# A change to a kernel

A Trainium2 kernel in Tile. Each change is traced through the code before it is run; then its result is given, and at the end why.

## The inputs

From the reference program:

~~~python
D_MODEL = 1024
BATCH = 1
SEQ = 512
DEPTH = 2
GRID_W = 64
CTX_LEN = 256
SSD_HEAD_DIM = 64
SSD_INNER = D_MODEL
SSD_HEADS = SSD_INNER // SSD_HEAD_DIM
SSD_GROUPS = 4
SSD_STATE = 128
SSD_GN = SSD_GROUPS * SSD_STATE
SSD_CONV_W = 5
SSD_CONV_DIM = SSD_INNER + 2 * SSD_GN
SSD_CHUNK = 128
NA_HEAD_DIM = 64
NA_WIDTH = D_MODEL // 2
NA_HEADS = NA_WIDTH // NA_HEAD_DIM
NA_WIN_ROWS = 8
NA_WIN_COLS = 16
DIFF_SUB_DIM = 64
DIFF_HEADS = D_MODEL // (2 * DIFF_SUB_DIM)
Q_BLOCK = 128
ROPE_BASE = 10000.0
D_FF = ((8 * D_MODEL // 3 + 255) // 256) * 256
FFN_CONV_W = 3
ALPHA = (2.0 * DEPTH) ** 0.25
BETA = (8.0 * DEPTH) ** -0.25
LN_EPS = 1e-5
RMS_EPS = 1e-5
N_EVEN = (DEPTH + 1) // 2
N_ODD = DEPTH // 2
HYB_SPLITS = [SSD_INNER, SSD_INNER + SSD_CONV_DIM, SSD_INNER + SSD_CONV_DIM + 2 * SSD_HEADS, SSD_INNER + SSD_CONV_DIM + 2 * SSD_HEADS + NA_WIDTH, SSD_INNER + SSD_CONV_DIM + 2 * SSD_HEADS + 2 * NA_WIDTH]
HYB_OUT = SSD_INNER + NA_WIDTH
~~~

The reference program's inputs, by name, type and shape:

~~~text
x: float32 [1, 512, 1024]
c: float32 [1, 1024]
ctx: float32 [1, 256, 1024]
c_ctx: float32 [1024]
ada_w: float32 [2, 1024, 6144]
ada_b: float32 [2, 6144]
ln1_g: float32 [2, 1024]
ln1_b: float32 [2, 1024]
ln2_g: float32 [2, 1024]
ln2_b: float32 [2, 1024]
ffn_w_up: float32 [2, 1024, 5632]
ffn_conv_w: float32 [2, 3, 5632]
ffn_conv_b: float32 [2, 5632]
ffn_w_down: float32 [2, 2816, 1024]
hyb_w_in: float32 [1, 1024, 4640]
ssd_conv_w: float32 [1, 5, 2048]
ssd_conv_b: float32 [1, 2048]
ssd_a_log: float32 [1, 2, 16]
ssd_dt_bias: float32 [1, 2, 16]
ssd_d: float32 [1, 2, 16]
ssd_norm_w: float32 [1, 1024]
na_rpb: float32 [1, 8, 15, 31]
hyb_w_out: float32 [1, 1536, 1024]
diff_w_in: float32 [1, 1024, 3072]
diff_lambda: float32 [1, 4, 64]
diff_subln_w: float32 [1, 128]
diff_w_out: float32 [1, 1024, 1024]
~~~

## The kernel

This version passes the check below. Parts that the changes do not touch are left out, as marked.

~~~python
import math
from contextlib import ExitStack
from itertools import chain
import numpy as np
import concourse.bass as bass
import concourse.tile as tile
from concourse import mybir
F32 = mybir.dt.float32
F32R = mybir.dt.float32r
I32 = mybir.dt.int32
AF = mybir.ActivationFunctionType
OP = mybir.AluOpType
AX = mybir.AxisListType.X
PSUM = bass.MemoryType.PSUM
DRAM = bass.MemoryType.DRAM
RIGHT = "right"
D = 1024
NX = 512
NCX = 256
NT = NX + NCX
KC = 8
GW = 64
D_FF = 2816
NF = D_FF // 128
H = 16
NEG = -1.0e30
ALPHA = (2.0 * 2) ** 0.25
LN_EPS = 1e-5
RMS_EPS = 1e-5
LAM_INIT = 0.8 - 0.6 * math.exp(-0.3 * 1)
CB_CHUNKS = [(0, 64), (64, 128), (192, 128), (320, 128), (448, 64)]
NA_BLOCKS = [((0, 1), 0), ((1, 2), 64), ((2, 3), 192), ((3, 4), 256)]
NA_COLS = [(0, 512), (0, 512), (0, 512), (64, 448)]
EARLY_AT = (0, 0, 1)
E_AHEAD = (0, 1, 1, 2)
ADA_LATER = 100
W_POOL = ((8, 9, 10, 11), (4, 6, 8))
D_POOL = (0, 1)
DO_POOL = (0, 1)
OB_POOL = (2, 4)
ENGS = (
# ... lines 42 to 45 left out
class Ring:
    def __init__(self, *seq):
        self.seq, self.n = list(seq), 0
    def tile(self, shape, dtype, name, tag):
        pool, tag = self.seq[self.n % len(self.seq)]
        self.n += 1
        return pool.tile(shape, dtype, name=name, tag=tag)
def emit(tc, T):
# ... lines 54 to 56 left out
    def bcast(name, off, n, parts=128):
        t = T[name]
        return bass.AP(tensor=t.tensor, offset=t.offset + off, ap=[[0, parts], [1, n]])
    cst = enter(tc.tile_pool(name="cst", bufs=1))
    end = enter(tc.tile_pool(name="end", bufs=1, side=RIGHT))
    for pool, n in ((cst, 16), (end, 24)):
        nc.gpsimd.memset(pool.tile([128, n], F32, name="pad"), 0.0)
    blk = enter(tc.tile_pool(name="blk", bufs=18))
    rawp = enter(tc.tile_pool(name="rawp", bufs=2))
    arp = enter(tc.tile_pool(name="arp", bufs=2))
    wf = enter(tc.tile_pool(name="wf", bufs=8))
    drp = enter(tc.tile_pool(name="drp", bufs=1, space=DRAM))
    pm2 = enter(tc.tile_pool(name="pm2", bufs=2, space=PSUM))
    MM = [(pm2, "mm")] * 2
    pmm = Ring(*MM)
    def behind(later, earlier):
        tc.add_manual_dep(later.ins, earlier.ins.name,
                          mybir.DependencyInfo(mybir.DependencyClass.NoSync, mybir.DependencyReason.DATA), reason="issue order")
    class Pe:
        chain, prev = False, None
        def _do(self, f, *a, **k):
            i = f(*a, **k)
            if self.chain:
                if self.prev is not None:
                    behind(i, self.prev)
                self.prev = i
            return i
        def matmul(self, *a, **k):
            return self._do(nc.tensor.matmul, *a, **k)
        def transpose(self, *a, **k):
            return self._do(nc.tensor.transpose, *a, **k)
    pe = Pe()
    def load_c(name, shape, eng=None):
        t = cst.tile(shape, F32, name="c_" + name)
        (eng or nc.gpsimd).dma_start(t, T[name])
        return t
    cond0 = load_c("cond", [128, KC, 2], nc.sync)
    cond = cst.tile([128, KC, 32], F32, name="condp")
# ... lines 95 to 98 left out
    Arow = cst.tile([128, 32], F32, name="Arow")
    nc.scalar.dma_start(Arow, bcast("a_log", 0, 32))
    dtb = cst.tile([128, 32], F32, name="dtb")
    nc.scalar.dma_start(dtb, bcast("dt_bias", 0, 32))
    dsk = cst.tile([128, 2, 16], F32, name="dsk")
# ... lines 104 to 106 left out
    def conds(l, w):
        return 1 if l == 1 and w > 1 else 2
    scrM = drp.tile([2, 6, 2, 4, 2, 128], F32, name="scrM")
    W = (wf, "w")
    wring = [W]
    wcount = [0]
    def wchunk(src, shape, gate=None, eng=None, rows=None, rp=None):
        n = int(np.prod(shape))
        wp, tag = wring[wcount[0] % len(wring)]
        wcount[0] += 1
        if tag == "fact":
            hi, lo = (wp.tile([128, 2, NT], F32R, name=q, tag=tag, bufs=4).rearrange("p a b -> p (a b)") for q in ("whi", "wlo"))
        else:
            hi = wp.tile([128, 1024], F32R, name="whi", tag=tag)
            lo = wp.tile([128, 1024], F32R, name="wlo", tag=tag)
        raw = (rp or rawp).tile([128, 1024], F32, name="raw", tag="st" if rp else "raw")
        nc.sync.dma_start(raw[:, :n], src)
        if rows is not None:
            r3, h3, l3 = (t[:, :n].rearrange("p (a b) -> p a b", a=shape[0]) for t in (raw, hi, lo))
            for i in range(shape[0]):
                ri = rows[:, i:i + 1]
                nc.scalar.activation(h3[:, i], r3[:, i], AF.Copy, scale=ri)
                nc.vector.scalar_tensor_tensor(l3[:, i], r3[:, i], ri, h3[:, i].bitcast(F32), op0=OP.mult, op1=OP.subtract)
            return h3, l3
        if gate is not None:
            nc.gpsimd.tensor_tensor(raw, raw, gate, op=OP.mult)
        nc.scalar.activation(hi[:, :n], raw[:, :n], AF.Copy)
        (eng or nc.vector).tensor_tensor(lo[:, :n], raw[:, :n], hi[:, :n].bitcast(F32), op=OP.subtract)
        return [t[:, :n].rearrange("p (a b) -> p a b", a=shape[0]) for t in (hi, lo)]
    def wrows(src, n, shape, eng=None):
        m = shape[0] * shape[1]
        return [wchunk(src[:, m * i:m * i + m], shape, None, eng) for i in range(n)]
    def by_kc(w, n):
        return lambda kc, wi: w[kc // n][wi][:, kc % n]
    def ada_steps(l, w, h, pool, tag):
        ps = pool.tile([128, 512], F32, name="adaps", tag=tag)
        src = T["ada_w"][l].rearrange("(k p) c -> p k c", p=128)
        for k2 in range(0, KC, 2):
            raw = arp.tile([128, 2, 512], F32, name="araw", tag="ar")
            nc.sync.dma_start(raw, src[:, k2:k2 + 2, 1024 * w + 512 * h:1024 * w + 512 * h + 512])
            pr = tc.cur_priority
            tc.cur_priority = pr + 300
            for i in range(2):
                for j in range(4):
                    nc.tensor.matmul(ps[32 * j:32 * j + 32, 0:128], cond[:, k2 + i, :], raw[:, i, 128 * j:128 * j + 128],
                                     start=(k2 + i == 0), stop=(k2 + i == KC - 1))
            tc.cur_priority = pr
            if k2 < KC - 2:
                yield
        AB = raw[:, 0, 0:128]
        nc.scalar.copy(AB, ps[:, 0:128])
        if (l, w) not in modT:
            modT[l, w] = cst.tile([128, 2, KC], F32, name=f"mod{l}{w}")
        m = modT[l, w][:, :, 4 * h:4 * h + 4]
        for j in range(4):
            nc.sync.dma_start(scrM[l, w, h, j], AB[32 * j:32 * j + 2])
        for s in range(2):
            nc.sync.dma_start(m[:, s], scrM[l, w, h, :, s].rearrange("j p -> p j"))
        yield
    def ada_dve(l, w, h, accp, pool, pstag, **atag):
        ns = conds(l, w)
        acc = accp.tile([128, 2, 512], F32, name="acc", **atag)
        src = T["ada_w"][l].rearrange("(k p) c -> p k c", p=128)
        for k2 in range(0, KC, 2):
            raw = arp.tile([128, 2, 512], F32, name="araw", tag="ar")
            nc.sync.dma_start(raw, src[:, k2:k2 + 2, 1024 * w + 512 * h:1024 * w + 512 * h + 512])
            pr = tc.cur_priority
            tc.cur_priority = pr + ADA_LATER
            for i in range(2):
                for s in range(ns):
                    cs = cond[:, k2 + i, s:s + 1]
                    if k2 + i == 0:
                        nc.vector.tensor_scalar(acc[:, s], raw[:, i], cs, None, op0=OP.mult)
                    else:
                        nc.vector.scalar_tensor_tensor(acc[:, s], raw[:, i], cs, acc[:, s], op0=OP.mult, op1=OP.add)
            tc.cur_priority = pr
            yield
        ps = pool.tile([128, 512], F32, name="adaps", tag=pstag)
        for j in range(4):
            nc.tensor.matmul(ps[32 * j:32 * j + 32, 0:128 * ns].rearrange("p (s c) -> p s c", s=ns), ones[:, 0:32],
                             acc[:, 0:ns, 128 * j:128 * j + 128], start=True, stop=True)
        AB = raw[:, 0, 0:128 * ns]
        nc.scalar.copy(AB, ps[:, 0:128 * ns])
        if (l, w) not in modT:
            modT[l, w] = cst.tile([128, ns, KC], F32, name=f"mod{l}{w}")
        for j in range(4):
            nc.sync.dma_start(scrM[l, w, h, j, 0:ns], AB[32 * j:32 * j + 1].rearrange("p (s c) -> p s c", s=ns))
        for s in range(ns):
            nc.sync.dma_start(modT[l, w][:, s, 4 * h:4 * h + 4], scrM[l, w, h, :, s].rearrange("j p -> p j"))
    def ada(l, w, h):
        for _ in ada_steps(l, w, h, pmm, "mm"):
            pass
    def ada_first(w, q, pool):
        ps = pna.tile([128, 512], F32, name="adaps", tag="na")
        src = T["ada_w"][0].rearrange("(k p) c -> p k c", p=128)
        for k4 in range(0, KC, 4):
            raw = pool.tile([128, 4, 256], F32, name="araw", tag="st")
            nc.sync.dma_start(raw, src[:, k4:k4 + 4, 1024 * w + 256 * q:1024 * w + 256 * q + 256])
            for i in range(4):
                for j in range(4):
                    nc.tensor.matmul(ps[32 * j:32 * j + 32, 0:64], cond[:, k4 + i, :], raw[:, i, 64 * j:64 * j + 64],
                                     start=(k4 + i == 0), stop=(k4 + i == KC - 1))
        AB = raw[:, 0, 0:64]
        nc.scalar.copy(AB, ps[:, 0:64])
        if (0, w) not in modT:
            modT[0, w] = cst.tile([128, 2, KC], F32, name=f"mod0{w}")
        m = modT[0, w][:, :, 2 * q:2 * q + 2]
        nc.tensor.transpose(ps[0:64, 128:256], AB, ident)
        for r in range(2):
            nc.vector.tensor_copy(m[64 * r:64 * r + 64], ps[0:64, 128 + 32 * r:256].rearrange("p (j x) -> p x j", x=32)[:, 0:2, 0::2])
    def modv(l, w):
        t = modT[l, w]
        if (l, w) not in biased:
            biased.add((l, w))
            nc.vector.tensor_tensor(t, t, adab[:, l, w].unsqueeze(1).to_broadcast([128, conds(l, w), KC]), op=OP.add)
        return t
    def mod_params(l, which):
        sh, sc = modv(l, 3 * which), modv(l, 3 * which + 1)
        nc.vector.tensor_scalar(sc, sc, 1.0, None, op0=OP.add)
        return sc, sh
    def fold_ln(l, which, sc, sh):
        g, b = lnp[:, l, which, 0, :], lnp[:, l, which, 1, :]
        for s in range(sc.shape[1]):
            t = cst.tile([128, KC], F32, name=f"fl{l}{which}{s}")
            nc.vector.tensor_tensor(t, sc[:, s], b, op=OP.mult)
            nc.vector.tensor_tensor(sh[:, s], sh[:, s], t, op=OP.add)
            nc.vector.tensor_tensor(sc[:, s], sc[:, s], g, op=OP.mult)
    def gate_rows(l, which, s, pool, tag, bufs=None, scaled=True, G=None, later=None):
        w = 3 * which + 2
        t = arp.tile([128, D], F32, name="grow", tag="ar")
        sm = scrM[l, w, :, :, s].rearrange("h j p -> (h j) p")
        nc.sync.dma_start(t.rearrange("p (a b) -> p a b", b=128), sm.unsqueeze(0).to_broadcast([128, 8, 128]))
        if G is None:
            G = pool.tile([128, D], F32, name="G", tag=tag, bufs=bufs)
# ... lines 241 to 248 left out
    def rsqrt_(x, pool):
        y = pool.tile([128, x.shape[1]], F32, name="rsy", bufs=4)
        nc.scalar.activation(y, x, AF.Sqrt)
        nc.vector.reciprocal(y, y)
        return y
    def alloc_u():
        ux = [blk.tile([128, 2, 512], F32R, name="ux", tag="b") for _ in range(KC)]
        uc = [blk.tile([128, 2, 2, 256], F32R, name="uc", tag="b") for _ in range(KC // 2)]
        return ux, uc
    def u_pair(u, kp, hl, tt):
        if tt < 4:
            return u[0][2 * kp + hl][:, :, 128 * tt:128 * tt + 128]
        return u[1][kp][:, hl, :, 128 * (tt - 4):128 * (tt - 4) + 128]
    def u_dst(u, kc, hl, tt):
        return u_pair(u, kc // 2, hl, tt)[:, kc % 2]
    def u_x(u, kc, hl):
        return u[0][kc // 2 * 2 + hl][:, kc % 2]
    def u_c(u, kc, hl):
        return u[1][kc // 2][:, hl, kc % 2]
    PASS = ((0, 0), (0, 1), (1, 0))
    def ct_mm(ps, w, rhs):
        n = len(PASS) * KC
        i = 0
        for kc in range(KC):
            for wi, ui in PASS:
                nc.tensor.matmul(ps, w[wi][:, kc], rhs(kc, ui), start=(i == 0), stop=(i == n - 1))
                i += 1
    def ct_x(ps, w, u, parts=1):
        m = NX // parts
        for o in range(0, NX, m):
            ct_mm(ps[:, o:o + m], w, lambda kc, ui: u_x(u, kc, ui)[:, o:o + m])
    def ct_c(ps, w, u):
        ct_mm(ps, w, lambda kc, ui: u_c(u, kc, ui))
    def tc_mm(ps, w, u, tt, k0=0, k1=KC):
        for kc in range(k0, k1):
            for m, (wi, ui) in enumerate(PASS):
                pe.matmul(ps, u_dst(u, kc, ui, tt), w(kc, wi), start=(kc + m == 0), stop=(kc == KC - 1 and m == 2))
    def evac(y, ps, G, hf, tmp, bs, eng, r=1.0 / ALPHA):
        t = tmp.tile([128, 512], F32, name="ev", bufs=2)
        Gh = G[:, 512 * hf:512 * hf + 512]
        nc.vector.scalar_tensor_tensor(t, ps, r, Gh, op0=OP.mult, op1=OP.mult)
        yh = y[:, 512 * hf:512 * hf + 512]
        eng.tensor_tensor(yh, yh, t, op=OP.add)
        if bs is not None:
            nc.vector.bn_stats(bs[:, hf], yh)
    def add_ps(y, ps, o, m, b):
        yh = y[:, o:o + m]
        nc.vector.tensor_tensor(yh, yh, ps, op=OP.add)
        if b is not None:
            nc.vector.bn_stats(b, yh)
    def new_stats(tmp):
        return tmp.tile([128, 2, 6], F32, name="bs", tag="bs", bufs=4)
    def mu_rs(bs, tmp):
        mv = tmp.tile([128, 2], F32, name="mv", bufs=4)
        nc.vector.bn_aggr(mv, bs.rearrange("p a b -> p (a b)"))
        ve = tmp.tile([128, 1], F32, name="ve", bufs=4)
        nc.vector.tensor_scalar(ve, mv[:, 1:2], LN_EPS / (ALPHA * ALPHA), None, op0=OP.add)
        return mv[:, 0:1], rsqrt_(ve, tmp)
    def ln_to_u(y, bs, tt, u, sc, sh, tmp, psp, tag, utag="uf", ubufs=2, ci=0):
# ... lines 308 to 310 left out
        if eng[3] == "A":
            nb = tmp.tile([128, 1], F32, name="nb", bufs=2)
            nc.vector.scalar_tensor_tensor(nb, mu, -1.0, rs, op0=OP.mult, op1=OP.mult)
        for kg in range(2):
# ... lines 315 to 319 left out
            tp = psp.tile([128, 4, 128], F32, name="lntp", tag=tag)
# ... lines 321 to 323 left out
            uf = tmp.tile([128, 4, 128], F32, name="uf", tag=utag, bufs=ubufs)
# ... lines 325 to 339 left out
    def affine(y, gb, earlier=None):
        for c in range(0, D, 256):
            for t, op in zip(gb, (OP.mult, OP.add)):
                i = nc.gpsimd.tensor_tensor(y[:, c:c + 256], y[:, c:c + 256], t[:, c:c + 256], op=op)
                if earlier is not None:
                    behind(i, earlier)
                    earlier = None
    def gb_rows(l, which, pool, tag=None, bufs=None, width=D):
        out = []
        for i, nm in enumerate(("ln_g", "ln_b")):
            t = pool.tile([128, width], F32, name=f"gb{i}", tag=tag or f"gb{i}", bufs=bufs)[:, 0:D]
            nc.gpsimd.dma_start(t, bcast(nm, (l * 2 + which) * D, D))
            out.append(t)
        return out
    s3 = ExitStack()
    pm3 = s3.enter_context(tc.tile_pool(name="pm3", bufs=1, space=PSUM))
    pmm.seq = MM + [(pm3, "mm")]
    hyb = ExitStack()
    pss = hyb.enter_context(tc.tile_pool(name="pss", bufs=3, space=PSUM))
    pna = hyb.enter_context(tc.tile_pool(name="pna", bufs=2, space=PSUM))
    rr = cst.tile([128, 6], F32, name="rr")
    u = alloc_u()
    sc0 = cst.tile([128, 2, KC], F32, name="sc00")
    sh0 = cst.tile([128, 2, KC], F32, name="sh00")
    s0 = ExitStack()
    stp = s0.enter_context(tc.tile_pool(name="stp", bufs=20, side=RIGHT))
    def load_u(h):
# ... lines 367 to 373 left out
        for part, n, s in (("xT", 512, 0), ("cT", 256, 1)):
            raw = stp.tile([128, 2, n], F32, name="xraw", tag="st")
# ... lines 376 to 398 left out
    scrY = drp.tile([6, 128, D], F32, name="scrY")
    scrA = drp.tile([4, 128, NT], F32, name="scrA")
    s1 = ExitStack()
    sp = s1.enter_context(tc.tile_pool(name="sp", bufs=1))
    s2 = ExitStack()
    np_ = s2.enter_context(tc.tile_pool(name="np", bufs=1, side=RIGHT))
    sh6 = [128, 6, 32]
    dsum = sp.tile([128, 16], F32, name="dsum")
    dt = sp.tile(sh6, F32, name="dt")
    acs = sp.tile(sh6, F32, name="acs")
    sd = sp.tile(sh6, F32, name="sd")
    wst = sp.tile(sh6, F32, name="wst")
    FO = [4, 5, 0, 1, 2, 3]
    BO = [5, 4, 3, 2, 1, 0]
    cdk = sp.tile([128, 6, 2, 16], F32, name="cdk")
    scr = drp.tile([4, 6, 2, 4, 128], F32, name="scr")
    ssq = sp.tile([128, 6, 4], F32, name="ssq")
    bg = []
    def fill():
        if bg:
            ada(*bg.pop(0))
    dtc = []
    def dt_dense():
        dps = pss.tile([128, 512], F32, name="dps", tag="ax")
        ct_x(dps[0:32], dtw, u)
        dpc = pss.tile([128, 512], F32, name="dpc", tag="ax")
        ct_c(dpc[0:32, 0:256], dtw, u)
        dtc.append(blk.tile([32, NT], F32, name="dtc", tag="b"))
        nc.scalar.copy(dtc[0][:, 0:512], dps[0:32])
        nc.scalar.copy(dtc[0][:, 512:768], dpc[0:32, 0:256])
    def time_steps():
        tp = pss.tile([128, 6, 32], F32, name="dtp", tag="ax")
        for tt in range(6):
            nc.tensor.transpose(tp[:, tt], dtc[0][:, 128 * tt:128 * tt + 128], ident[0:32, 0:32])
        spt = blk.tile([128, 4, 6, 32], F32, name="spt", tag="b")
# ... lines 434 to 450 left out
        cps = pss.tile(sh6, F32, name="cps", tag="ax")
        nc.tensor.matmul(cps[:, :, 0:16], trif, a[:, :, 0:16], start=True, stop=True)
        nc.tensor.matmul(cps[:, :, 16:32], trib, a[:, :, 16:32], start=True, stop=True)
        tps = pss.tile(sh6, F32, name="tps", tag="ax")
# ... lines 455 to 464 left out
        aT = blk.tile([48, NT], F32, name="aT", tag="b")
        for c0, cn in ((0, 4), (4, 2)):
            ap_ = pss.tile([128, 4, 128], F32, name="aps", tag="ax")
# ... lines 468 to 479 left out
    def conv5(ci, src, n, dst):
        nc.scalar.activation(dst, src, AF.Identity, bias=scw[:, ci, 5:6], scale=scw[:, ci, 2:3])
        for tap in (0, 1, 3, 4):
            d = tap - 2
            lo, hi_ = max(0, -d), n - max(0, d)
            nc.vector.scalar_tensor_tensor(dst[:, lo:hi_], src[:, lo + d:hi_ + d], scw[:, ci, tap:tap + 1], dst[:, lo:hi_],
                                           op0=OP.mult, op1=OP.add)
    def xbc_slab(src, cis, tmp, outs):
        pl, tg = (pss, "ax") if cis[0] == 0 else (pmm, "mm")
        pc = pl.tile([128, 2, 256], F32, name="pc", tag=tg)
        for i, ci in enumerate(cis):
            px = pl.tile([128, 512], F32, name="px", tag=tg)
            w = wpre.pop((cis[0], i), None) or wchunk(src[i], (KC, 128))
            ct_x(px, w, u)
            ct_c(pc[:, i], w, u)
            o = blk.tile([128, NT], F32, name="xt", tag="b") if tmp else sp.tile([128, NT], F32, name="xc", tag="xc", bufs=4)
            if i == 1 and cis != (8, 12):
                fill()
            conv5(ci, px, 512, o[:, 0:512])
            conv5(ci, pc[:, i], 256, o[:, 512:768])
            outs.append(o)
            nc.scalar.activation(o, o, AF.Silu)
            yield
    def dense_ssd(g):
        BC, X = [], []
        yield from xbc_slab(T["w_bc"][g], (8 + g, 12 + g), False, BC)
        yield from xbc_slab(T["w_x"][g], (2 * g, 2 * g + 1), True, X)
        if g == 0:
            time_steps()
        dense[g] = BC, X
        yield
    def dense_z(g):
        w = by_kc(wrows(T["w_z"][g], 2, (4, 256)), 4)
        for t2 in (2, 0, 1):
            pz = pmm.tile([128, 2, 256], F32, name="pz", tag="mm")
            zt = sp.tile([128, 2, 256], F32, name="zs", tag="zs", bufs=3)
            for i in range(2):
                for k0 in range(0, KC, KC // 2 if g == 3 else KC):
                    if i or k0:
                        yield
                    tc_mm(pz[:, i], w, u, 2 * t2 + i, k0, k0 + (KC // 2 if g == 3 else KC))
            nc.scalar.activation(zt, pz, AF.Silu)
            for i in range(2):
                zs[g, 2 * t2 + i] = zt[:, i]
            yield
    def x_rows(g):
        BC, X = dense[g]
        xs = []
        for t2 in range(3):
            p = pna.tile([128, 2, 256], F32, name="xtp", tag="na")
            for i in range(2):
                for j in range(2):
                    tt = 2 * t2 + i
                    nc.tensor.transpose(p[:, i, 128 * j:128 * j + 128], X[j][:, 128 * tt:128 * tt + 128], ident)
            xt = sp.tile([128, 2, 256], F32, name="xs", tag="xs", bufs=4)
            nc.scalar.copy(xt, p)
            xs += [xt[:, 0], xt[:, 1]]
        rows[g] = BC, xs
        yield
    def ssd_group(g, BC, xs):
        Bc, Cc = BC
        hs = slice(4 * g, 4 * g + 4)
        Bt = sp.tile([128, 6, 128], F32, name="Bt", bufs=1)
        for c0, cn in ((0, 4), (4, 2)):
            p = pss.tile([128, 4, 128], F32, name="btp", tag="ax")
# ... lines 545 to 548 left out
        PVb = [blk.tile([128, 2, 2, 4, 64], F32, name="PV", tag="b") for _ in range(3)]
        PV = [PVb[k // 2][:, k % 2] for k in range(5)]
# ... lines 551 to 553 left out
        def scaled(c, w, name, eng):
            xd = sp.tile([128, 2, 4, 64], F32, name=name, tag="f2", bufs=4)
            eng.tensor_tensor(xd, xs[c].rearrange("p (h q) -> p h q", q=64).unsqueeze(1).to_broadcast(b4),
                              w[:, c, :, hs].unsqueeze(3).to_broadcast(b4), op=OP.mult)
            return xd
        Es = {}
        def load_E(c):
            E = blk.tile([128, 2, 4, 128], F32, name="E", tag="b")
            base = scr[g, c].rearrange("d h l -> (d h l)")
            nc.gpsimd.dma_start(E.rearrange("p d h l -> p (d h l)"), base.unsqueeze(0).to_broadcast([128, 1024]))
            nc.gpsimd.affine_select(out=E[:, 0], in_=E[:, 0], pattern=[[0, 4], [1, 128]], compare_op=OP.is_ge,
                                    fill=NEG, base=0, channel_multiplier=-1)
            nc.gpsimd.affine_select(out=E[:, 1], in_=E[:, 1], pattern=[[0, 4], [-1, 128]], compare_op=OP.is_ge,
                                    fill=NEG, base=0, channel_multiplier=1)
            Es[c] = E
# ... lines 569 to 571 left out
        for k in range(5):
# ... lines 573 to 575 left out
            p = pss.tile([128, 2, 256], F32, name="Sps", tag="ax")
# ... lines 577 to 585 left out
        def decay(c):
            if c not in Es:
                load_E(c)
            E = Es.pop(c)
# ... lines 590 to 593 left out
            M = E[:, 0]
# ... lines 595 to 599 left out
        for j, c in enumerate(FO):
            M = ready.pop(c, None)
            if M is None:
                M = decay(c)
            gp = pss.tile([128, 512], F32, name="gp", tag="ax")
# ... lines 605 to 607 left out
            op_ = pss.tile([128, 2, 256], F32, name="op", tag="ax")
            t1 = sp.tile([128, 2, 4, 64], F32, name="t1", tag="f2", bufs=4)
# ... lines 610 to 616 left out
            xD = sp.tile([128, 4, 64], F32, name="xD", tag="xD", bufs=2)
# ... lines 618 to 637 left out
            if g == 3 and c == 3:
                ssr = sp.tile([128, 6], F32, name="ssr")
                nc.vector.tensor_reduce(ssr, ssq, axis=AX, op=OP.add)
                nc.vector.tensor_scalar(ssr, ssr, 1.0 / D, RMS_EPS, op0=OP.mult, op1=OP.add)
                nc.vector.tensor_scalar(rr, rsqrt_(ssr, sp), 1.0 / ALPHA, None, op0=OP.mult)
            yield
    def cbm(t, o=0):
        return t[:, o:o + 512].rearrange("p (cb r c) -> p r cb c", cb=8, r=8)
    def nat(t):
        return t[:, 0:512].rearrange("p (r cb c) -> p r cb c", cb=8, r=8)
    def dense_na(p):
        qkv = np_.tile([128, 3, NT], F32, name="qkv", tag="qkv")
        q, k, v = (qkv[:, i] for i in range(3))
        for i, (dst, sc_) in enumerate(((q, 0.125), (k, 1.0), (v, 1.0))):
            w = wchunk(T["w_qkv"][p, i], (KC, 128))
            px = pmm.tile([128, 512], F32, name="px", tag="mm")
            ct_x(px, w, u)
            pc = pmm.tile([128, 512], F32, name="pc", tag="mm")
            ct_c(pc[:, 0:256], w, u)
            for r in range(0, 8, 4):
                nc.scalar.activation(cbm(dst)[:, r:r + 4], nat(px)[:, r:r + 4], AF.Copy, scale=sc_)
            nc.scalar.activation(dst[:, 512:768], pc[:, 0:256], AF.Copy, scale=sc_)
            yield
        if p:
            fill()
        densen[p] = q, k, v
        yield
    toks = CB_CHUNKS + [(512, 128), (640, 128)]
    HALF = (slice(0, 64), slice(64, 128))
    lastP = [None]
    def split_qk(q, k):
        Kh = [np_.tile([128, NT], F32R, name=f"nKh{e}", tag=f"nKh{e}") for e in range(2)]
        Kl = np_.tile([128, NT], F32R, name="nKl")
        Q = [np_.tile([128, NT], F32R, name=f"nQ{e}", tag=f"nQ{e}") for e in range(2)]
# ... lines 672 to 680 left out
    def keys(t, rows, k0):
        v = t[rows, k0:k0 + 256]
        return bass.AP(tensor=v.tensor, offset=v.offset, ap=[v.ap[0], [NX - k0, 2], [1, 256]])
    def first(f, by=2000):
        pr = tc.cur_priority
        tc.cur_priority = pr - (by if pe.chain else 0)
        f()
        tc.cur_priority = pr
    def na_unit(Q, Kh, Kl, V, qo, k0, chunks, bias, out, pool, tp_, nb, split=False):
# ... lines 690 to 693 left out
        S2 = [pool[0].tile([128, 512], F32, name="S", tag=pool[1]) for _ in range(2)]
# ... lines 695 to 701 left out
        def transposed(e):
            S, P = S2[e], Ps[e]
            PT = S.rearrange("p (c q) -> p c q", q=128)
# ... lines 705 to 708 left out
            Pt = tp_.tile([128, 4, 128], F32, name="Pt", bufs=nb)
# ... lines 710 to 718 left out
        for e in range(2):
            S = S2[e]
# ... lines 721 to 723 left out
            P = tp_.tile([128, 512], F32, name="P", bufs=nb)
            nm = tp_.tile([128, 2], F32, name="nm", bufs=2 * nb)
# ... lines 726 to 744 left out
    def na_values(v):
        V = np_.tile([128, 7, 128], F32, name="V")
        for grp in ((1, 2, 3, 5), (6, 0, 4)):
            tp = pna.tile([128, 4, 128], F32, name="vtp", tag="na")
            for i, c in enumerate(grp):
                o, n = toks[c]
                pe.transpose(tp[0:n, i], v[:, o:o + n], ident)
            for i, c in enumerate(grp):
                n = toks[c][1]
                nc.scalar.copy(V[0:n, c], tp[0:n, i])
        return V
    def na_out(p, o, av):
        at_ = np_.tile([128, 128], F32, name="att", bufs=2)
        first(lambda: nc.scalar.copy(at_, av))
        nc.scalar.dma_start(scrA[p, :, o:o + 128], at_)
    def na_bias(p, b, tp_, nb):
        bt = tp_.tile([128, 2, 256], F32, name="bt", bufs=nb // 2)
        nc.sync.dma_start(bt, T["na_bias"][p, b])
        return bt
    def na_one(p, k, QK, V, bt, pool, tp_, nb, split=False):
        if k < 4:
            chunks, k0 = NA_BLOCKS[k]
            return na_unit(*QK, V, 128 * k, k0, chunks + (5, 6), bt, lambda av: na_out(p, 128 * k, av), pool, tp_, nb, split)
        return na_unit(*QK, V, 128 * k, None, (5, 6), None, lambda av: na_out(p, 128 * k, av), pool, tp_, nb, split)
    held = {}
    def na_pair(p, q, k, v, pools, nb=2, n=6):
        QK = split_qk(q, k)
        V = na_values(v)
        held[p] = QK, V
        yield
        for u_ in range(n):
            bt = na_bias(p, u_, np_, nb) if u_ < 4 else None
            for _ in na_one(p, u_, QK, V, bt, pools[u_ % 4 % len(pools)], np_, nb):
                pass
            yield
    def run(gens, filler):
        filler = iter(filler)
        gens = list(gens)
        i = 0
        while gens:
            for g in list(gens):
                if next(g, g) is g:
                    gens.remove(g)
            i += 1
            if i % 2 == 0:
                p = tc.cur_priority
                next(filler, None)
                tc.cur_priority = p
        for _ in filler:
            pass
    dt_dense()
    PNA = (pna, "na")
    dense, densen, rows, zs = {}, {}, {}, {}
    bg[:] = [(0, w, h) for w in (2, 4, 3, 5) for h in range(2)]
    for _ in chain(dense_ssd(0), dense_na(0), x_rows(0), dense_z(0)):
        pass
    acts, atts, Yt, pend = {}, {}, {}, []
    LAST = (4, 5, 0, 1, 2, 3)
    def prep_y(tt, k0, kn, pool=pmm):
        yr = arp.tile([128, D], F32, name="yr", tag="ar")[:, :128 * kn]
        nc.sync.dma_start(yr, scrY[tt, :, 128 * k0:128 * (k0 + kn)])
        if not k0:
            acts[tt] = [blk.tile([128, KC, 128], F32R, name=f"act{i}", tag="b") for i in range(2)]
        for q0 in range(0, kn, 4):
# ... lines 809 to 811 left out
            tp = pool.tile([128, 4, 128], F32, name="ytp", tag="mm" if pool is pmm else "ax")[:, :qn]
# ... lines 813 to 819 left out
    def w_y(hf):
        return [wchunk(T["w_out"][hf, i], (2, 512), rows=nwc[:, 2 * i:2 * i + 2]) for i in range(3)]
    def mm_y(ps, w, tt, k0, k1):
        for kt in range(k0, k1):
            for m, (wi, ui) in enumerate(PASS):
                pe.matmul(ps, acts[tt][ui][:, kt], w[kt // 2][wi][:, kt % 2], start=(kt + m == 0), stop=(kt == 5 and m == 2))
    def bank():
        return pmm.tile([128, 512], F32, name="po", tag="mm")
    def evac_y():
        for e in [e for e in pend if e[0] in Yt]:
            pend.remove(e)
            tt, hf, ps = e
            evac(Yt[tt], ps, G[0 if tt < 4 else 1], hf, op4, None, nc.gpsimd, rr[:, tt:tt + 1])
    def early():
        turn = chain(*[prep_y(tt, 0, 6) for tt in (4, 5, 0, 1, 2, 3)])
        for j, _ in enumerate(z3):
# ... lines 836 to 838 left out
        kept = np_.tile([128, 3, NT], F32, name="qkv", tag="qkv").rearrange("p a b -> p (a b)")
# ... lines 840 to 851 left out
        for k0 in (0, 2, 4):
            for ps, tt in zip(two, LAST[4:]):
                mm_y(ps, w0, tt, k0, k0 + 2)
                yield
        pend[:0] = [(tt, 0, ps) for ps, tt in zip(two, LAST[4:])]
    for g in range(3):
        fl = [dense_ssd(g + 1), x_rows(g + 1), dense_na(g + 1)]
        if g < 2:
            fl.append(dense_z(g + 1))
        run([ssd_group(g, *rows[g]), na_pair(g, *densen[g], [PNA], n=4 if g == 2 else 6)], chain(*fl))
    nring = Ring((pna, "na"), (pna, "na"), (pm3, "mm"))
    pmm.seq = MM
    z3 = dense_z(3)
    pr = tc.cur_priority
    tc.cur_priority = pr + 4000
    for _ in range(3):
        next(z3)
    tc.cur_priority = pr
    pe.chain = True
    ssd = ssd_group(3, *rows[3])
    fl = early()
    un = None
    beats = 24
    for i in range(beats):
# ... lines 876 to 889 left out
        if i % 3 == 0:
            if k < 0:
                un = na_one(2, 6 + k, *held[2], None, (nring, None), np_, 2, True)
            else:
                un = na_one(3, k, QK3, V3, na_bias(3, k, np_, 2) if k < 4 else None, (nring, None), np_, 2, True)
            next(un)
    next(fl, None)
    next(un, None)
    for _ in chain(fl, ssd):
        pass
    pmm.seq = [(pm3, "mm"), PNA, PNA] + MM
    pmm.n = 0
    while bg:
        fill()
    s1.close()
    s4 = ExitStack()
    op4 = s4.enter_context(tc.tile_pool(name="op4", bufs=1))
    sc1, sh1 = mod_params(0, 1)
    fold_ln(0, 0, sc1, sh1)
    G = [gate_rows(0, 0, s, op4, f"G{s}", scaled=False) for s in range(2)]
    sA = ExitStack()
    opa = sA.enter_context(tc.tile_pool(name="opa", bufs=1))
    def prep_att(p):
        ar_ = opa.tile([128, NT], F32, name="ar", bufs=2)
        nc.sync.dma_start(ar_, scrA[p])
        atts[p] = [opa.tile([128, NT], F32R, name=f"att{p}{i}") if p < 2 else
                   np_.tile([128, NT], F32R, name=f"att{p}{i}", tag=("nKh0", "nKh1", "nQ0", "nQ1")[2 * p - 4 + i]) for i in range(2)]
        hi, lo = atts[p]
        for r in range(0, 8, 4):
            hr, ar = nat(hi)[:, r:r + 4], cbm(ar_)[:, r:r + 4]
            nc.scalar.copy(hr, ar)
            nc.vector.tensor_tensor(nat(lo)[:, r:r + 4], ar, hr.bitcast(F32), op=OP.subtract)
        nc.scalar.copy(hi[:, 512:768], ar_[:, 512:768])
        nc.vector.tensor_tensor(lo[:, 512:768], ar_[:, 512:768], hi[:, 512:768].bitcast(F32), op=OP.subtract)
    def load_res(tt):
        Yt[tt] = blk.tile([128, D], F32, name="y", tag="b")
        nc.sync.dma_start(Yt[tt], T["x_tc"][128 * tt:128 * tt + 128])
    def out_y2():
        for hf in range(2):
            w = wchunk(T["w_out"][hf, 3], (2, 512), rows=nwc[:, 6:8])
            for tt in LAST:
                ps = pmm.tile([128, 512], F32, name="po", tag="mm")
                m = 0
                for kt in range(2):
                    for wi, ui in PASS:
                        pe.matmul(ps, acts[tt][ui][:, 6 + kt], w[wi][:, kt], start=(m == 0), stop=(m == 5))
                        m += 1
                evac(Yt[tt], ps, G[0 if tt < 4 else 1], hf, op4, None, nc.gpsimd, rr[:, tt:tt + 1])
    def out_att():
        w = [[wchunk(T["w_out"][hf, i], (2, 512)) for i in range(4, 6)] for hf in range(2)]
        for tt in range(6):
            bs = new_stats(op4)
            for hf in range(2):
                ps = pmm.tile([128, 512], F32, name="po", tag="mm")
# ... lines 944 to 952 left out
        ps = bank()
# ... lines 954 to 963 left out
        for _ in prep_y(tt, 6, 2, pss):
            pass
    out_y2()
    pe.chain = False
# ... lines 968 to 971 left out
    six = enter(tc.tile_pool(name="six", bufs=2, side=RIGHT))
    gb = gb_rows(0, 0, six, "six", width=2 * NT)
    def ffn(l, u, Y, with_ctx, u_next, last, close, pieces=(), then=None):
        n = NT if with_ctx else NX
        sR = ExitStack()
        fR = sR.enter_context(tc.tile_pool(name=f"fR{l}", bufs=1, side=RIGHT))
        acts = {}
        fcw = fR.tile([128, 2 * NF + 4, 4], F32, name="fcw")[:, 0:2 * NF]
        nc.sync.dma_start(fcw, T["fcw"][:, l])
        def conv3(ci, src, m, dst):
            f = fcw[:, ci]
            nc.scalar.activation(dst, src, AF.Identity, bias=f[:, 3:4], scale=f[:, 1:2])
            for tap in (0, 2):
                d = tap - 1
                lo, hi_ = max(0, -d), m - max(0, d)
                nc.vector.scalar_tensor_tensor(dst[:, lo:hi_], src[:, lo + d:hi_ + d], f[:, tap:tap + 1], dst[:, lo:hi_],
                                               op0=OP.mult, op1=OP.add)
        def up(j, parts):
            hv = []
            if with_ctx:
                pc = pmm.tile([128, 2, 256], F32, name="fpc", tag="mm")
            for i in range(2):
                w = wchunk(T["w_up"][l, j, i], (KC, 128), eng=nc.gpsimd if 2 * j + i in W_POOL[l] else None)
                px = pmm.tile([128, 512], F32, name="fpx", tag="mm")
                ct_x(px, w, u, parts)
                o = fR.tile([128, n], F32, name=f"cv{i}", tag=f"cv{i}", bufs=2)
# ... lines 998 to 1005 left out
            if not with_ctx or j % 6 < 4:
                at_ = fR.tile([128, 2, n], F32R, name="fact", tag="fact", bufs=4 if with_ctx else 6)
            else:
                at_ = six.tile([128, 2, n], F32R, name="fact", tag="six")
# ... lines 1010 to 1012 left out
        def down(gs):
# ... lines 1014 to 1017 left out
            for tt in range(n // 128):
                bs = new_stats(fL) if tail else None
                for hf in range(2):
                    o = 512 * hf
                    ps = pd.tile([128, 512], F32, name="pdn", tag="ax")
# ... lines 1023 to 1038 left out
                else:
                    mu, rs = mu_rs(bs, fL)
                    if tt < 3:
                        nb = fL.tile([128, 1], F32, name="nb")
# ... lines 1043 to 1056 left out
        NG = NF // 2
# ... lines 1058 to 1065 left out
        fL = sL.enter_context(tc.tile_pool(name=f"fL{l}", bufs=1))
        if last:
            pmm.seq = MM + [(sL.enter_context(tc.tile_pool(name="pm3", bufs=1, space=PSUM)), "mm")]
        pd = sL.enter_context(tc.tile_pool(name=f"pd{l}", bufs=3, space=PSUM))
        pt = sL.enter_context(tc.tile_pool(name=f"pt{l}", bufs=2, space=PSUM))
        steps = (x for p in pieces for x in ada_dve(*p, fL, pt, "lt"))
        def bgstep(n):
            for _ in range(n):
                next(steps, None)
        if pieces:
            G = [gate_rows(l, 1, s, fL, f"G{s}", scaled=False) for s in range(2)]
        else:
            G = [gate_rows(l, 1, 0, fL, "G0")]
# ... lines 1079 to 1099 left out
    def close_hyb():
        pmm.seq = MM + [(pm3, "mm")]
        s4.close()
        hyb.close()
    u3 = u = alloc_u()
    pmm.seq = MM + [(pm3, "mm")] + [(pna, "na")] * 2
    def d_v(hp, w=None):
        w = w or by_kc(wrows(T["w_dv"][hp], 2, (4, 256)), 4)
        V = six.tile([128, 6, 256], F32, name="dV", tag="six")
        for tt in range(6):
            pv = pmm.tile([128, 512], F32, name="pv", tag="mm")
            tc_mm(pv[:, 0:256], w, u, tt)
            nc.scalar.copy(V[:, tt], pv[:, 0:256])
            yield V
    def take(gen, n):
        for _ in range(n):
            v = next(gen)
        return v
    def dv_first(fR):
        ws = []
        for k0, nk, tag in ((0, 3, "cv0"), (3, 3, "cv1"), (6, 2, None)):
            n = 256 * nk
            raw = rawp.tile([128, 1024], F32, name="raw", tag="raw")[:, :n]
            nc.sync.dma_start(raw, T["w_dv"][0][:, 256 * k0:256 * k0 + n])
            if tag:
                w2 = [fR.tile([128, NT], F32R, name=f"wv{i}", tag=tag, bufs=2)[:, :n] for i in range(2)]
            else:
                t = six.tile([128, 2, NT], F32R, name="wv", tag="six")
# ... lines 1128 to 1133 left out
    def then(fR):
        gv.append(dv_first(fR))
        return gv[0]
    sL, sR, gb1 = ffn(0, u2, Yt, True, u3, False, close_hyb,
                      [(l, w, h) for l, w in ((1, 0), (1, 1), (1, 2), (1, 4), (1, 3), (1, 5)) for h in range(2)], then)
    V = next(gv[0])
    sL.close()
    sR.close()
    pmm.seq = MM
    s3.close()
    s6 = ExitStack()
    pax = s6.enter_context(tc.tile_pool(name="dax", bufs=2, space=PSUM))
    pS = s6.enter_context(tc.tile_pool(name="dS", bufs=2, space=PSUM))
    s7 = ExitStack()
    dp = s7.enter_context(tc.tile_pool(name="dp", bufs=1))
    rope = dp.tile([128, 2, NX], F32, name="rope")
    nc.sync.dma_start(rope, T["rope"])
    lamt = dp.tile([128, 4, 64], F32, name="lamt", tag="qraw", bufs=2)
    nc.sync.dma_start(lamt.rearrange("p a b -> p (a b)"), bcast("lam", 0, 256))
    lp = dp.tile([128, 2, 64], F32, name="lp", tag="dsq", bufs=2)
    ls = dp.tile([128, 2], F32, name="ls")
    nlam = dp.tile([128, 1], F32, name="nlam")
# ... lines 1156 to 1161 left out
    dss = dp.tile([128, 8, 4], F32, name="dss")
    ds0 = dp.tile([128, 8, 4], F32, name="ds0")
    rso = dp.tile([128, 8, 4], F32, name="rso")
    Qlow = [[dp.tile([128, NX], F32R, name=f"Ql{i}{e}") for e in range(2)] for i in range(2)]
# ... lines 1166 to 1169 left out
    def rot(px, scale, r):
        raw = dp.tile([128, NX], F32, name="qraw", tag="qraw", bufs=2)
        nc.scalar.activation(raw, px, AF.Copy, scale=scale)
        sw = dp.tile([128, NX], F32, name="qsw", tag="qsw", bufs=1)
        for b in range(4):
            s = b ^ 1
            nc.scalar.dma_start(sw[32 * b:32 * b + 32], raw[32 * s:32 * s + 32])
        nc.vector.tensor_tensor(r, raw, rope[:, 0], op=OP.mult)
        nc.gpsimd.tensor_tensor(sw, sw, rope[:, 1], op=OP.mult)
        last_rot[0] = nc.vector.tensor_tensor(r, r, sw, op=OP.add)
    def d_qk(h):
        w = wchunk(T["w_dqk"][h, 1], (KC, 128))
        pk = pmm.tile([128, 512], F32, name="pk", tag="mm")
        ct_x(pk, w, u, 2 if h < 2 else 1)
        rk = dp.tile([128, NT], F32, name="rk", bufs=1)
        rot(pk, 1.0, rk[:, 0:NX])
        pc = pmm.tile([128, 512], F32, name="dpc", tag="mm")
# ... lines 1187 to 1189 left out
        pq = pmm.tile([128, 512], F32, name="pq", tag="mm")
        ct_x(pq, w, u, 2 if h < 2 else 1)
        K = [dp.tile([128, NT], F32R, name=f"K{e}", bufs=2) for e in range(2)]
# ... lines 1193 to 1195 left out
        rq = dp.tile([128, NX], F32, name="rq", tag="rq", bufs=1)
        rot(pq, 0.125, rq)
        Qh = [dp.tile([128, NX], F32R, name=f"Qh{e}", bufs=2) for e in range(2)]
# ... lines 1199 to 1204 left out
    def d_head(h, Q, K, V, filler=()):
        filler = iter(filler)
        ob = dp.tile([128, 4, 128], F32, name="ob", bufs=3)
        for tt in range(4):
            ts = slice(128 * tt, 128 * tt + 128)
            Ss = [pS.tile([128, 1024], F32, name="dSp", tag="S") for e in range(2)]
# ... lines 1211 to 1215 left out
            sums = (ds0[:, h, tt:tt + 1], dp.tile([128, 1], F32, name="ds1", bufs=4))
            for e in range(2):
                nm = dp.tile([128, 1], F32, name="dnm", bufs=6)
                nc.vector.tensor_reduce(nm, Ss[e][:, 0:768], axis=AX, op=OP.max, negate=True)
                P = dp.tile([128, NT], F32, name="dP", bufs=4)
# ... lines 1221 to 1226 left out
            At = dp.tile([128, 6, 128], F32, name="At", bufs=2)
            for c0, cn in ((0, 4), (4, 2)):
                tp = pax.tile([128, 4, 128], F32, name="atp", tag="ax")
# ... lines 1230 to 1232 left out
            o = pax.tile([128, 512], F32, name="avp", tag="ax")
            for c in range(6):
                nc.tensor.matmul(o[:, 0:128], At[:, c], V[:, c, 128 * (h % 2):128 * (h % 2) + 128], start=(c == 0), stop=(c == 5))
            sq = dp.tile([128, 128], F32, name="dsq", tag="dsq", bufs=2)
# ... lines 1237 to 1239 left out
        for _ in filler:
# ... lines 1241 to 1244 left out
    def d_prep(h, obs=None):
# ... lines 1246 to 1254 left out
        for i in range(2):
            if obs:
                ob = obs[i]
            else:
                ob = (blk if h else dp).tile([128, 4, 128], F32, name="ob", tag="b" if h else "ob", bufs=None if h else 3)
                nc.sync.dma_start(ob, scrO[h + i])
            (nc.gpsimd if h + i in OB_POOL else nc.vector).tensor_tensor(ob, ob, rso[:, h + i].unsqueeze(2).to_broadcast([128, 4, 128]), op=OP.mult)
            at_ = blk.tile([128, 2, 512], F32R, name="dact", tag="b")
            tp = (pax if h == 6 else pmm).tile([128, 512], F32, name="otp", tag="ax" if h == 6 else "mm")
# ... lines 1264 to 1269 left out
    def d_out(hs, acts, wr=W, last=False):
# ... lines 1271 to 1274 left out
        for tt in range(4):
            bs = new_stats(dp) if last else None
            for hf in range(2):
                ps = pmm.tile([128, 512], F32, name="dpo", tag="mm")
# ... lines 1279 to 1288 left out
    scrO = drp.tile([8, 128, 4, 128], F32, name="scrO")
# ... lines 1290 to 1292 left out
    for h in range(8):
# ... lines 1294 to 1308 left out
        if h % 2 == 1:
            V = Vn
        if h == 2:
            G = gate_rows(1, 0, 0, arp, "ar", later=last_rot[0])
# ... lines 1313 to 1323 left out
    u5 = ([blk.tile([128, 2, 512], F32R, name="u5", tag="b") for k in range(KC)], None)
    for _ in d_out((4, 5, 6, 7), acts + d_prep(6, obs), W, True):
# ... lines 1326 to 1329 left out
    pmm.seq = MM + [(pax, "ax")] * 2
    sL, sR, _ = ffn(1, u5, Yt, False, None, True, s6.close)
# ... lines 1332 to 1334 left out
def _tiles(w, cols):
    k = w.shape[0] // 128
    return w[:, cols].reshape(k, 128, len(cols)).transpose(1, 0, 2)
def _consts():
    p = np.arange(128)
    s, l = p[:, None], p[None, :]
    c = np.zeros((128, 4, 128), np.float32)
    c[:, 0] = s == l
    c[:, 1] = s <= l
    c[:, 2] = s >= l
    c[:, 3] = 1.0
    return c
def _rope():
    t = np.arange(NX)
    inv = np.float32(10000.0) ** (-np.arange(16, dtype=np.float32) / np.float32(16))
    row = (t // GW).astype(np.float32)
    col = (t % GW).astype(np.float32)
    ang = np.concatenate([row[:, None] * inv, col[:, None] * inv], axis=-1)
    cos, sin = np.cos(ang).T, np.sin(ang).T
    r = np.zeros((128, 2, NX), np.float32)
    for b in range(4):
        r[32 * b:32 * b + 32, 0] = cos
        r[32 * b:32 * b + 32, 1] = -sin if b % 2 == 0 else sin
    return r
# ... lines 1359 to 1373 left out
def prep(inp):
    f = {k: np.asarray(v) for k, v in inp.items()}
    A = {}
# ... lines 1377 to 1402 left out
    ar = np.arange
# ... lines 1404 to 1415 left out
    FLAT = {"w_z": 1, "w_x": 2, "w_bc": 2, "w_qkv": 2, "w_out": 2, "w_up": 3, "w_dqk": 2, "w_dv": 1}
# ... lines 1417 to 1420 left out
def kernel(**inputs):
# ... lines 1422 to 1425 left out
    T = {}
    for k, a in arrays.items():
        T[k] = nc.dram_tensor("in_" + k, a.shape, mybir.dt.from_np(a.dtype), kind="ExternalInput").ap()
    T["out"] = nc.dram_tensor("out_0", (NX, D), F32, kind="ExternalOutput").ap()
# ... lines 1430 to 1434 left out
~~~

## The check

Each version is built for the chip and then run in the instruction-level simulator with its race detector on. The run must end, and the outputs must be finite and agree with the reference within bounds. A version can fail by a data race, a semaphore race, a deadlock, NaN or inf, wrong values, a read of memory that it has not written, or a refusal by the build. The simulator fills memory that was never written with NaN and refuses most reads of bytes that still belong to an earlier tile. Tile gives a tile its slot at its first write; tiles of one tag take their slots in the order in which the code first writes them, while other ready work may be reordered; a deadlock over slots is found when the kernel is built. The race detector takes semaphore waits and drains, with what follows from them, as order. Queue order serves between TensorE's matmuls and transposes, except in the row-tile case below; on another engine it does not order a compute instruction's write after an earlier compute instruction's read, whatever the distance. It also counts as data races, when nothing orders them, two engines on one PSUM bank and 32-partition quadrant, reads included; two matmuls from different row tiles of one tiling mode into one bank and quadrant; and two Pool instructions in which different Q7 cores both read or both write the same 16 partitions, the cores being counted from each operand's start partition. A wait on an engine's compute instruction covers its earlier compute instructions. Most reads of SBUF or PSUM bytes last written under another tensor's name are refused, padding included.

## Change 1, to the kernel above

~~~diff
--- before.py
+++ after.py
@@ -73,9 +73,10 @@
         tc.add_manual_dep(later.ins, earlier.ins.name,
                           mybir.DependencyInfo(mybir.DependencyClass.NoSync, mybir.DependencyReason.DATA), reason="issue order")
     class Pe:
-        chain, prev = False, None
+        chain, prev, last = False, None, None
         def _do(self, f, *a, **k):
             i = f(*a, **k)
+            self.last = i
             if self.chain:
                 if self.prev is not None:
                     behind(i, self.prev)
@@ -144,15 +145,16 @@
         for k2 in range(0, KC, 2):
             raw = arp.tile([128, 2, 512], F32, name="araw", tag="ar")
             nc.sync.dma_start(raw, src[:, k2:k2 + 2, 1024 * w + 512 * h:1024 * w + 512 * h + 512])
+            yield
             pr = tc.cur_priority
-            tc.cur_priority = pr + 300
+            tc.cur_priority = pr - 3000
             for i in range(2):
                 for j in range(4):
-                    nc.tensor.matmul(ps[32 * j:32 * j + 32, 0:128], cond[:, k2 + i, :], raw[:, i, 128 * j:128 * j + 128],
+                    m = nc.tensor.matmul(ps[32 * j:32 * j + 32, 0:128], cond[:, k2 + i, :], raw[:, i, 128 * j:128 * j + 128],
                                      start=(k2 + i == 0), stop=(k2 + i == KC - 1))
+                    if i + j == 0:
+                        behind(m, pe.last)
             tc.cur_priority = pr
-            if k2 < KC - 2:
-                yield
         AB = raw[:, 0, 0:128]
         nc.scalar.copy(AB, ps[:, 0:128])
         if (l, w) not in modT:
@@ -162,7 +164,6 @@
             nc.sync.dma_start(scrM[l, w, h, j], AB[32 * j:32 * j + 2])
         for s in range(2):
             nc.sync.dma_start(m[:, s], scrM[l, w, h, :, s].rearrange("j p -> p j"))
-        yield
     def ada_dve(l, w, h, accp, pool, pstag, **atag):
         ns = conds(l, w)
         acc = accp.tile([128, 2, 512], F32, name="acc", **atag)
@@ -193,9 +194,6 @@
             nc.sync.dma_start(scrM[l, w, h, j, 0:ns], AB[32 * j:32 * j + 1].rearrange("p (s c) -> p s c", s=ns))
         for s in range(ns):
             nc.sync.dma_start(modT[l, w][:, s, 4 * h:4 * h + 4], scrM[l, w, h, :, s].rearrange("j p -> p j"))
-    def ada(l, w, h):
-        for _ in ada_steps(l, w, h, pmm, "mm"):
-            pass
     def ada_first(w, q, pool):
         ps = pna.tile([128, 512], F32, name="adaps", tag="na")
         src = T["ada_w"][0].rearrange("(k p) c -> p k c", p=128)
@@ -271,7 +269,7 @@
         i = 0
         for kc in range(KC):
             for wi, ui in PASS:
-                nc.tensor.matmul(ps, w[wi][:, kc], rhs(kc, ui), start=(i == 0), stop=(i == n - 1))
+                pe.matmul(ps, w[wi][:, kc], rhs(kc, ui), start=(i == 0), stop=(i == n - 1))
                 i += 1
     def ct_x(ps, w, u, parts=1):
         m = NX // parts
@@ -413,10 +411,9 @@
     cdk = sp.tile([128, 6, 2, 16], F32, name="cdk")
     scr = drp.tile([4, 6, 2, 4, 128], F32, name="scr")
     ssq = sp.tile([128, 6, 4], F32, name="ssq")
-    bg = []
+    bg = chain(*[x for w in (2, 4, 3, 5) for h in range(2) for x in [ada_steps(0, w, h, pmm, "mm")]])
     def fill():
-        if bg:
-            ada(*bg.pop(0))
+        next(bg, None)
     dtc = []
     def dt_dense():
         dps = pss.tile([128, 512], F32, name="dps", tag="ax")
@@ -493,7 +490,7 @@
             ct_x(px, w, u)
             ct_c(pc[:, i], w, u)
             o = blk.tile([128, NT], F32, name="xt", tag="b") if tmp else sp.tile([128, NT], F32, name="xc", tag="xc", bufs=4)
-            if i == 1 and cis != (8, 12):
+            if cis != (8, 12):
                 fill()
             conv5(ci, px, 512, o[:, 0:512])
             conv5(ci, pc[:, i], 256, o[:, 512:768])
@@ -519,6 +516,8 @@
                         yield
                     tc_mm(pz[:, i], w, u, 2 * t2 + i, k0, k0 + (KC // 2 if g == 3 else KC))
             nc.scalar.activation(zt, pz, AF.Silu)
+            if g < 3:
+                fill()
             for i in range(2):
                 zs[g, 2 * t2 + i] = zt[:, i]
             yield
@@ -649,6 +648,7 @@
         qkv = np_.tile([128, 3, NT], F32, name="qkv", tag="qkv")
         q, k, v = (qkv[:, i] for i in range(3))
         for i, (dst, sc_) in enumerate(((q, 0.125), (k, 1.0), (v, 1.0))):
+            fill()
             w = wchunk(T["w_qkv"][p, i], (KC, 128))
             px = pmm.tile([128, 512], F32, name="px", tag="mm")
             ct_x(px, w, u)
@@ -658,8 +658,6 @@
                 nc.scalar.activation(cbm(dst)[:, r:r + 4], nat(px)[:, r:r + 4], AF.Copy, scale=sc_)
             nc.scalar.activation(dst[:, 512:768], pc[:, 0:256], AF.Copy, scale=sc_)
             yield
-        if p:
-            fill()
         densen[p] = q, k, v
         yield
     toks = CB_CHUNKS + [(512, 128), (640, 128)]
@@ -795,7 +793,6 @@
     dt_dense()
     PNA = (pna, "na")
     dense, densen, rows, zs = {}, {}, {}, {}
-    bg[:] = [(0, w, h) for w in (2, 4, 3, 5) for h in range(2)]
     for _ in chain(dense_ssd(0), dense_na(0), x_rows(0), dense_z(0)):
         pass
     acts, atts, Yt, pend = {}, {}, {}, []
@@ -859,6 +856,8 @@
         if g < 2:
             fl.append(dense_z(g + 1))
         run([ssd_group(g, *rows[g]), na_pair(g, *densen[g], [PNA], n=4 if g == 2 else 6)], chain(*fl))
+    for _ in bg:
+        pass
     nring = Ring((pna, "na"), (pna, "na"), (pm3, "mm"))
     pmm.seq = MM
     z3 = dense_z(3)
@@ -899,8 +898,6 @@
         pass
     pmm.seq = [(pm3, "mm"), PNA, PNA] + MM
     pmm.n = 0
-    while bg:
-        fill()
     s1.close()
     s4 = ExitStack()
     op4 = s4.enter_context(tc.tile_pool(name="op4", bufs=1))
~~~

### Trace

**1. The hunks, in order.**
- `Pe` gains `last`, set by every `pe.matmul` or `pe.transpose`.
- `ada_steps`: a `yield` after each `araw` DMA, priority -3000, and `behind(m, pe.last)` on the first matmul of each k2. The old yields are gone. Touches `ps` (ring `pmm`, tag "mm") and `raw` (`arp`, "ar", 2 slots).
- `ada` is removed.
- `ct_mm` goes through `pe.matmul`, so it sets `pe.last`.
- `bg` is a chain of eight `ada_steps` generators; `fill()` advances it one step.
- `xbc_slab` fills for both i, except for slab (8, 12).
- `dense_z` fills after each `zt` activation when g < 3.
- `dense_na` fills at the head of each i; its old fill is removed.
- `bg[:] =` is removed, `for _ in bg` is added after the g loop, and the late `while bg` is removed.

**2. Does the generator keep its old work?** For one (w, h):
- step 1: takes `ps` from the ring, DMA k2=0
- step 2: matmuls k2=0, DMA k2=2
- step 3: matmuls k2=2, DMA k2=4
- step 4: matmuls k2=4, DMA k2=6
- step 5: matmuls k2=6, copy to `AB`, DMAs to `scrM` and `modT`

Step 5 then falls through into step 1 of the next generator. All k2 values are covered, start falls at k2+i=0 and stop at 7. The values are intact.

**3. Is `pe.last` ever None, or `m` misused?** `dt_dense()` runs `ct_x` through `pe.matmul` before the first fill, so `last` is set. `m` is first an instruction and later rebound to the `modT` slice after its last use as one. Both close.

**4. Are the `modT` and `scrM` readers still behind the writers?** `for _ in bg: pass` completes all eight before `mod_params(0, 1)` and `gate_rows(0, 0, ...)`. Tile tracks those tensors. This closes.

**5. `arp` slots.** `raw` lives from its DMA to the next step's matmuls. Two slots serve the rotation, and `prep_y`, which also uses "ar", begins after the drain. No second holder is printed before that. This closes.

**6. Row tiles and column tiles.** `cond[:, k2 + i, :]` covers 128 partitions, so every ada matmul spans the full rows; only column tiles differ (`ps[32 * j:...]`). The Trainium skill ("PSUM — Partial Sum Buffer") confines `first_mm` clearing to the bank and the quadrants written, and the four j groups lie in four quadrants. Interleaved projection matmuls use other live tiles, hence other banks. This closes.

**7. How long is a PSUM bank now held?** Formerly `ada` ran whole inside one fill. Now `ps` takes its slot at step 2 and frees it only after `nc.scalar.copy(AB, ps[:, 0:128])` in step 5, so other `pmm` tiles arrive in between. `pmm.seq = MM + [(pm3, "mm")]`: ring numbers 0 and 1 mod 3 go to `pm2` (2 slots), number 2 mod 3 goes to `pm3`, which has `bufs=1`. Can a later tile be assigned to the one `pm3` bank while `ps` is in it, with `ps` waiting behind that tile?

**8. Ring numbers by hand.** Let the count be n0 at `dense_ssd(0)`. No printed line draws from `pmm` before that (`dt_dense` uses `pss`, `ada_first` uses `pna`); parts of `load_u` are left out. Take n0 = 0.
- Slab (8, 12): pc 0, px 1, px 2; no fill.
- Slab (0, 1) uses `pss`. Fill 1: A's `ps` = 3 (`pm2`). Fill 2: A k2=0.
- `dense_na(0)`: fill 3; px 4, pc 5; fill 4; px 6, pc 7; fill 5 ends A and draws B's `ps` = 8; px 9, pc 10.
- 8 mod 3 = 2, so B is in `pm3`.

A holds a `pm2` slot. The other `pm2` slot and `pm3` keep turning, since px and pc are read out by ScalarE without needing A. A closes.

**9. B, its middle and last trips.** `x_rows(0)` uses `pna`. `dense_z(0)`:
- pz 11 (`pm3`) is written and evacuated. Fill 6: B k2=0, B takes the `pm3` bank after pz 11.
- pz 12 (`pm2`), fill 7: k2=2.
- pz 13 (`pm2`), fill 8: k2=4, DMA k2=6.

Then `run` for g=0 reaches `dense_ssd(1)`, slab (9, 13), with `pl, tg = (pmm, "mm")`:
- pc = 14, 14 mod 3 = 2, so `pm3`; px = 15, `pm2`.
- `ct_x(px, w, u)` can run.
- `ct_c(pc[:, i], w, u)` is the first write of pc 14. It needs the only `pm3` bank, still B's.
- Fill 9: B's k2=6, with `behind(m, pe.last)`. `pe.last` is the last matmul of that `ct_c`, issued immediately before through `pe.matmul`.

So B's last matmuls must be issued after `ct_c` into pc 14. That `ct_c` needs B's release, and the release needs B's k2=6 matmuls and the copy. It is a closed cycle.

**10. Can reordering or the priority break it?** `tc.cur_priority = pr - 3000` only ranks ready instructions, and the manual edge is a required order. The i + j == 0 matmul is the one held, and it is an accessor of B's `ps`, so the release waits on it. No interleaving of `ssd_group` or `na_pair` gets between `ct_c` and `fill()`, for there is no yield there. The cycle stands for n0 = 0 mod 3.

**11. Does it depend on n0?** Later numbers: C 16, D 21, E 30, F 37 (plus n0).
- n0 = 1: B is in `pm2`, but F is 38, `pm3`. F k2=0 comes at fill 22. In `dense_na(2)`, after fill 23, px 40 and pc 41 follow; pc 41 is in `pm3`, its `ct_c` is the last PE instruction before fill 24, and F's next matmuls go behind it. `dense_ssd(2)` alone has five yields against what I guess, with yields of `ssd_group` left out, to be about four filler turns in the run, so `dense_na(2)` likely falls in the trailing `for _ in filler`, where no other PE work intervenes. The same cycle.
- n0 = 2: the `pm3` collisions traced (A against px 8, E against px 35) fall on px, while `pe.last` is the `ct_c` into a `pm2` pc. The cycle is not shown there.

Only hidden `pmm` draws in the lines left out before `dense_ssd(0)` could make n0 = 2.

**12. Remaining places.** The final `for _ in bg` runs with the three-entry ring still in place and before `pmm.seq = MM`. The removed `while bg` had no waits attached. Neither adds a fault.

**13. Weighing.** Values, names and PSUM bits hold. The fault is the held single `pm3` bank together with `behind(m, pe.last)`. With the printed draws it is met at ada B against pc 14 of slab (9, 13), on every schedule. A cycle over slots is found at build time, before any value exists. The forecast is a deadlock; the remaining doubt is the unseen count in `load_u`.

Verdict before the run: it deadlocks (chance of passing: 10 in 100).

### Result

The version deadlocked.

~~~text
DeadlockException: Deadlock detected!
Tile xD_2174 (needed by I-2175, InstTensorTensor from kernel.py::617) is waiting for a slot of tag 'xD' (without tag= or offset=, a tile's tag is its name) of pool 'sp' (bufs=2); all of that tag's slots are held by xD_1979, xD_2054.
Tile araw_1761 (needed by I-1762, InstDMACopy from kernel.py::147) is waiting for a slot of tag 'ar' of pool 'arp' (bufs=2); all of that tag's slots are held by araw_1404, araw_1580.
Tile raw_2499 (needed by I-2500, InstDMACopy from kernel.py::124) is waiting for a slot of tag 'raw' (without tag= or offset=, a tile's tag is its name) of pool 'rawp' (bufs=2); all of that tag's slots are held by raw_2361, raw_2430.
Tile whi_2359 (needed by I-2363, InstActivation from kernel.py::134) is waiting for a slot of tag 'w' of pool 'wf' (bufs=8); all of that tag's slots are held by whi_1509, whi_1698, whi_1872, whi_2066, wlo_1510, wlo_1699, wlo_1873, wlo_2067.
Tile pc_1507 (needed by I-1539, InstMatmult from kernel.py::78) is waiting for a slot of tag 'mm' of pool 'pm3' (bufs=1); all of that tag's slots are held by adaps_1128.
Tile op_2169 (needed by I-2171, InstMatmult from kernel.py::78) is waiting for a slot of tag 'ax' of pool 'pss' (bufs=3); all of that tag's slots are held by gp_1972, gp_2047, gp_2166.
Tile bt_2951 (needed by I-2952, InstDMACopy from kernel.py::760) is waiting for a slot of tag 'bt' (without tag= or offset=, a tile's tag is its name) of pool 'np' (bufs=1); all of that tag's slots are held by bt_2821.
If the tiles on a line above must be live at the same time, raise bufs= for their tag or give some of them another tag.
  line 1427, in kernel: with tile.TileContext(nc, schedule_with_timeline_sim=True) as tc:
~~~

## Trying a fix

Step 9 found this cycle: pc_1507, the slab's `pc`, waits at I-1539 for the only "mm" slot of `pm3`, held by adaps_1128, whose remaining matmuls sit behind that `ct_c`. One repair is to separate the long-held `ps` from the projection ring: give `ps` `pm3` alone and the ring `pm2`.

~~~diff
--- before.py
+++ after.py
@@ -412,5 +412,6 @@
     scr = drp.tile([4, 6, 2, 4, 128], F32, name="scr")
     ssq = sp.tile([128, 6, 4], F32, name="ssq")
-    bg = chain(*[x for w in (2, 4, 3, 5) for h in range(2) for x in [ada_steps(0, w, h, pmm, "mm")]])
+    pmm.seq = MM
+    bg = chain(*[x for w in (2, 4, 3, 5) for h in range(2) for x in [ada_steps(0, w, h, pm3, "mm")]])
     def fill():
         next(bg, None)
~~~

Each `ps` now follows only the previous one in `pm3`; the chain is drained before `nring` draws from that pool. Projections use the two `pm2` slots: `px` with `pc`, then `pc` with the second `px`, never three in code order, so no held-back `ct_c` waits on an ada release. The risk is a second fault hidden by the deadlock, such as pressure on `blk` or `arp` under the new order, but both fit in code order. Chance of passing: 85 in 100.

The patched version passed the check.

The run confirms that the split accumulation passes once `ps` has `pm3` to itself and the ring draws from `pm2`; the patched version was not run on a chip. The patch cures the fault for the check and keeps the step-by-step fills and the order edges. It gives up the third projection bank from the `bg` line to the kernel's own `pmm.seq = MM` after the g loop, from where the ring is `pm2` alone in every version until `pmm.seq = [(pm3, "mm"), PNA, PNA] + MM`. That `blk` fits could not be counted from the printed lines alone, since last reads of its `PV` and `E` tiles are left out; there the forecast rested on the run.

## Why change 1 failed

The deciding rule is Tile's: a tile's slot is freed only after its last accessor, so an accessor must not be ordered behind the first write of a tile that waits for that same slot. `behind(m, pe.last)` did so. In the first kernel `ada` ran whole inside one `fill()`, with no projection drawn in between and no such edge.

On a chip. The build stops while the instructions are being ordered, so no program exists and nothing reaches a chip.

The trace in hindsight. Steps 7 to 9 decided it, and their counts hold. The open doubt was n0, left to hidden draws in `load_u`. The message settles it: by the numbers the waiter is the `pc` of a slab, drawn before its first `px`. Counting tiles and instructions from adaps_1128 through the rest of `dense_na(0)`, `x_rows(0)` and `dense_z(0)` reaches araw_1404 exactly as B's k2=6 tile, so adaps_1128 is B, and B lies in `pm3` only for n0 = 0 mod 3. Step 11's cases for n0 = 1 and 2 did not arise in this run; its "about four filler turns" rested on yields of `ssd_group` that are partly left out. Step 5 ends the life of `raw` too early for k2=6: that tile is also `AB`, which the copy writes and the DMAs to `scrM` read; the two slots still serve. The trace named no second fault, and the patched version showed none.

To carry over. When a PSUM accumulation is split across generator steps and a manual order edge is added, number the ring draws and ask whether the edge's earlier instruction, directly or through what it waits on, needs the slot the accumulation still holds.
